# A change to a kernel

A Trainium2 kernel in raw Bass. Each change is traced through the code before it is run; then its result is given, and at the end why.

## The inputs

From the reference program:

~~~python
D_MODEL = 1024
BATCH = 1
SEQ = 512
DEPTH = 1
D_MIX = D_MODEL
D_MLSTM = D_MIX // 2
D_POOL = D_MIX - D_MLSTM
N_MLSTM_HEADS = 4
HEAD_DIM = D_MLSTM // N_MLSTM_HEADS
POOL_WINDOWS = (2, 4, 8, 16)
N_POOL_GROUPS = len(POOL_WINDOWS)
POOL_GROUP_DIM = D_POOL // N_POOL_GROUPS
N_DIRS = 2
N_GATE_COLS = N_DIRS * 2 * N_MLSTM_HEADS
D_IN_PROJ = 4 * D_MLSTM + N_GATE_COLS + D_POOL
D_FF = 4 * D_MODEL
CHUNK = 128
EPS = 1e-6
SSD_EXPAND = 2
D_INNER = SSD_EXPAND * D_MODEL
SSD_HEAD_DIM = 64
SSD_HEADS = D_INNER // SSD_HEAD_DIM
SSD_GROUPS = 4
SSD_HEADS_PER_GROUP = SSD_HEADS // SSD_GROUPS
SSD_STATE = 128
SSD_CONV = 4
SSD_CHUNK = 128
SSD_CONV_DIM = D_INNER + 2 * SSD_GROUPS * SSD_STATE
MLA_HEADS = 16
MLA_Q_LORA = 256
MLA_KV_LORA = 128
MLA_NOPE = 64
MLA_ROPE = 32
MLA_QK_DIM = MLA_NOPE + MLA_ROPE
MLA_V_DIM = 64
MLA_WIDTH = MLA_HEADS * MLA_V_DIM
ROPE_THETA = 10000.0
ATTN_Q_BLOCK = 128
D_FF_2 = 2816
FFN_CONV = 3
NORM_EPS = 1e-6
OFF_Z = D_INNER
def setup_inputs(seed=0):
    out = dict(first_inputs(seed))
    for name, value in second_inputs(seed + 1).items():
        if name != "x":
            out[name + "_2"] = value
    return out
def setup_inputs(seed=0):
    import zlib
    import numpy as np
    out = dict(_drawn_inputs(seed))
    spreads = {}
    factors = {'b_igate': 8.0,
     'g_head': 4.433,
     'norm_mix_g_2': 3.298,
     'conv_ssd_b_2': 4.123,
     'ssd_norm_g_2': 19.63,
     'q_a_norm_g_2': 8.0,
     'kv_a_norm_g_2': 8.0,
     'q_norm_g_2': 8.0,
     'k_norm_g_2': 8.0,
     'gate_b_2': 8.0,
     'norm_ffn_g_2': 11.54,
     'conv_ffn_b_2': 12.9,
     'd_skip_2': 42.096}
    for name, (base, spread) in spreads.items():
        noise = np.random.default_rng([zlib.crc32(name.encode()), seed]).standard_normal(out[name].shape)
        drawn = base * np.exp(spread * noise) if base else spread * noise
        out[name] = __import__('jax').numpy.asarray(drawn.astype(out[name].dtype))
    for name, factor in factors.items():
        out[name] = (out[name] * factor).astype(out[name].dtype)
    return out
~~~

## The kernel

This version passes the check below. Parts that the changes do not touch are left out, as marked.

~~~python
import numpy as np
import concourse.bass as bass
import concourse.mybir as mybir
P = 128
S = 512
D = 1024
KT = D // P
TOK = S // P
EPS = 1e-6
H1, DH = 4, 128
G1 = 36
WINDOWS = (2, 4, 8, 16)
SSD_H, SSD_P, SSD_G, XS_T, BC_T, TAPS = 32, 64, 4, 16, 8, 4
QH, QK, NOPE, ROPE, VD = 16, 96, 64, 32, 64
HU = 8
UP_T, TAPS_F = 22, 3
PAD = 8
SLAB = 16 * P
SLOTS = 3
# ... lines 20 to 37 left out
SLAB0, SLABS, FREED, PLACE, _freed, _freed_wide = {}, {}, {}, [], 0, 2
for _name, _whole, _first, _n in PLAN:
    SLAB0[_name], SLABS[_name] = len(PLACE), _n
    PLACE += range(STORED[_whole] + _first, STORED[_whole] + _first + _n)
    if _name in WIDE:
        FREED[_name], _freed_wide = _freed_wide, _freed_wide + _n
    elif _name not in OWN_BANKS:
        FREED[_name], _freed = _freed, _freed + 2 * _n
# ... lines 46 to 56 left out
def build(nc, x_d, slabs_d, ada_d, cols_d, gate_w_d, pool_w_d, consts_d, inv_d, rope_d, qkg_d, out_d):
# ... lines 58 to 60 left out
    K = 1024
    def at(name, shape, dt, offset):
        return nc.alloc_sbuf_tensor_at(name, [P] + shape, dt, offset=base + offset)
    x = at("x", [KT, S], f32, 0)
    raw = at("raw", [SLOTS, SLAB], f32, 16 * K)
    w_lo = at("w_lo", [SLOTS, SLAB], f32r, 16 * K)
    w_hi = at("w_hi", [SLOTS, SLAB], f32r, 40 * K)
    h = at("h", [2 * KT, S], f32r, 64 * K)
    h_hi, h_lo = h[:, 0:KT, :], h[:, KT:, :]
    A = 96 * K
# ... lines 71 to 95 left out
    ada_chunk = [at(f"ada_chunk_{n}", [2048], f32, place) for n, place in enumerate(ADA_AT)]
    ada_sum = [at(f"ada_sum_{n}", [2048], f32, place) for n, place in enumerate((SUM1, SUM2))]
# ... lines 98 to 129 left out
    h3_hi, h3_lo = h3[:, 0:KT, :], h3[:, KT:, :]
    u4 = at("u4", [2 * KT, S], f32r, A + 32 * K)
    u4_hi, u4_lo = u4[:, 0:KT, :], u4[:, KT:, :]
    xbc = at("xbc", [XS_T + BC_T, S], f32, A)
    qa = at("qa", [3, S], f32, A + 48 * K)
    mz = at("mz", [S], f32, A + 54 * K)
    xdt = at("xdt", [TOK, SSD_H * SSD_P], f32, 64 * K)
    cpad = at("cpad", [2, S + 4], f32, 0)
    cacc = at("cacc", [2, S], f32, 4 * K + 256)
    sm = at("sm", [1280], f32, A + 88 * K)
    p2 = [at(f"p2_{n}", [1280], f32, off) for n, off in enumerate((A + 93 * K, A + 98 * K, 0, 5 * K))]
    drow = at("drow", [4, S], f32, A + 88 * K)
# ... lines 142 to 153 stand in the diff
    ys_hi = at("ys_hi", [XS_T, S], f32r, 64 * K)
    ys_lo = at("ys_lo", [XS_T, S], f32r, A)
    mix = at("mix", [8, S], f32, A + 32 * K)
    gm = at("gm", [8, S], f32, A + 88 * K)
    q2 = at("q2", [QH, S], f32, A + 56 * K)
# ... lines 159 to 162 left out
    tt = [at(f"tt_{n}", [HU, QK], f32, place) for n, place in enumerate((A + 48 * K, A + 51 * K, 80 * K))]
    tsq = [at(f"tsq_{n}", [HU, QK], f32, place) for n, place in enumerate((12 * K, 83 * K))]
# ... lines 165 to 176 left out
    p3 = [at(f"p3_{n}", [1280], f32, place) for n, place in enumerate((80 * K, A + 48 * K))]
# ... lines 178 to 188 left out
    banks = [nc.alloc_psum_tensor(f"bank{n}", [P, S], f32) for n in range(8)]
    sems = {}
    def sem(name):
        if name not in sems:
            sems[name] = nc.alloc_semaphore(name)
        return sems[name]
    def col(name, n=0, first=0, rows=P):
        return cols[first:first + rows, bass.ds(COLS[name] + n, 1)]
# ... lines 197 to 203 left out
        def tell(self, ins, name, value):
            ins.then_inc(sem(name), 1)
            self.eng.wait_ge(sem(name), value)
# ... lines 207 to 238 left out
    sum_banks, z_banks = [banks[n] for n in (3, 4)], [banks[n] for n in (0, 5)]
# ... lines 240 to 242 left out
    def unit_product(eng, n):
        if n % 4 == 3 and n != 11:
            eng.wait_ge(sem("tile_done"), 2 * (UQ_AT + (UKV_AT,))[min(n // 4, 2)] + 2)
# ... lines 246 to 250 left out
    with block:
        @block.sync
        def _(sp):
# ... lines 254 to 258 left out
            for n in range(N_SLABS):
# ... lines 260 to 268 left out
                if n == SLAB0["xbc"] + 1:
                    sp.wait_ge(sem("bank_free_wide"), FREED["ff2b"] + KT)
                    sp.dma_start(spill_x, x[:]).then_inc(sem("x_spilled"), 16)
                if n >= SLOTS:
                    sp.wait_ge(sem("tile_done"), 2 * (n - SLOTS) + 2)
# ... lines 274 to 278 left out
                if n == UKV_AT:
                    sp.dma_start(raw[:, n % SLOTS, :].rearrange("p (c e) -> p c e", c=2),
                                 slabs_d[PLACE[n]:PLACE[n] + 2, :, 0:SLAB // 2].rearrange("c p e -> p c e"))\
                      .then_inc(sem(f"raw_in{n % SLOTS}"), 16)
                else:
                    sp.dma_start(raw[:, n % SLOTS, 0:width(n)], slabs_d[PLACE[n], :, 0:width(n)])\
                      .then_inc(sem(f"raw_in{n % SLOTS}"), 16)
# ... lines 286 to 290 left out
        def _(act):
            do = Steps(act, "act_step")
            n_sq, n_root = 0, 0
            def fn(out, in_, f, **kw):
                return act.activation(out, in_, f, **kw)
            def tile_ready(name, t):
                act.wait_ge(sem("tile_done"), 2 * SLAB0[name] + t + 1)
            def free(ins, name, t):
                do.tell(ins, "bank_free", FREED[name] + t + 1)
            def weight_head(n):
                act.wait_ge(sem(f"raw_in{n % SLOTS}"), 16 * (n // SLOTS) + 16)
                if n >= SLOTS:
                    act.wait_ge(sem("tile_done"), 2 * (n - SLOTS) + 2)
# ... lines 304 to 451 left out
            for half, name in enumerate(("ff1a", "ff1b")):
                for t in range(16):
# ... lines 454 to 456 left out
                    free(fn(relu[:, t % 2, :], banks[t % 2][:], ACT.Relu), name, t)
                    if t % 2:
                        weight_head(SLAB0[name] + t // 2 + 2)
                for n in range(8):
                    weight_head(SLAB0[name.replace("1", "2")] + n + 2)
                    if name == "ff1b":
                        unscaled_head(3, n, h_hi, gain[:, n:n + 1], ("bank_free_wide", FREED["ff2b"]))
# ... lines 464 to 466 left out
            weight_head(SLAB0["xbc"])
            heads(3, place=h3_hi)
            root_copy(2)
            act.wait_ge(sem("bank_free"), FREED["misc"] + 2)
            for t in (2, 3):
                tile_ready("misc", t)
                free(fn(qa[:, t, :] if t < 3 else mz[:], banks[t % 2][:], ACT.Copy), "misc", t)
            weight_head(SLAB0["xbc"] + 1)
# ... lines 475 to 477 left out
            def latent_roots():
                act.wait_ge(sem("latent_mean"), 2)
                for n, width in enumerate((2 * P, P)):
                    do.tell(fn(rs_l[:, n, :], latent_banks[n][:], ACT.Sqrt, scale=D / width, bias=eps), "latent_root", n + 1)
# ... lines 482 to 484 left out
            do(fn(small[0:32, 1:2], col("a_log", 0, 0, 32), ACT.Exp))
            do.tell(fn(drow[0:32, 3, :], drow[0:32, 2, :], ACT.Ln), "dt_ln", 1)
            act.wait_ge(sem("cpad_zeroed"), 1)
            def conv_in(n):
                tile_ready("xbc", n)
                if n >= 2:
                    act.wait_ge(sem("conv_done"), n - 1)
                do(fn(cpad[:, n % 2, TAPS - 1:TAPS - 1 + S], banks[n % 2][:], ACT.Copy))
                free(fn(cacc[:, n % 2, :], banks[n % 2][:], ACT.Identity, scale=col("conv_w", TAPS * n + TAPS - 1), bias=col("conv_b", n)),
                     "xbc", n)
                if n % 2:
                    weight_head(SLAB0["xbc"] + n // 2 + 2)
            def conv_out(n):
                act.wait_ge(sem("conv_done"), n + 1)
                do.tell(fn(xbc[:, n, :], cacc[:, n % 2, :], ACT.Silu), "xbc_ready", n + 1)
            conv_in(0)
            for n in range(XS_T + BC_T):
                if n + 1 < XS_T + BC_T:
                    conv_in(n + 1)
                conv_out(n)
                if n == 5:
                    latent_roots()
                if n == 3:
# ... lines 508 to 521 stand in the diff
                if hd >= 4:
                    act.wait_ge(sem("pv2_done"), TOK * (hd // 2 - 1))
                for j, lo, hi, used in paired(0):
                    if j < TOK - 1:
                        ins = fn(e2[:, used + P:used + hi - lo], sum_banks[hd % 2][:, lo + P:hi], ACT.Exp, bias=shift[:, j, :])
                        if j < TOK - 2:
# ... lines 528 to 530 left out
                for j, lo, hi, used in paired(0):
                    ins = fn(e2[:, used:used + P], clipped[:, hd % 2, lo:lo + P], ACT.Exp, bias=shift[:, j, :])
                    if j != TOK - 2:
                        do(ins)
                    else:
                        do.tell(ins, "e2_made", hd + 1)
# ... lines 537 to 553 stand in the diff
                     "gates", t)
                if t % 2:
                    weight_head(SLAB0["gates"] + t // 2 + 2)
            act.dma_start(rope[:], rope_d).then_inc(sem("rope_in"), 16)
            act.dma_start(qk_g[:], qkg_d).then_inc(sem("rope_in"), 16)
            weight_head(SSD_AT[1] + 1)
            act.wait_ge(sem("gain_turned"), 1)
            do.tell(fn(nope_gain[0:NOPE, :], banks[5][0:NOPE, 0:1], ACT.Copy), "gain_ready", 1)
# ... lines 562 to 564 left out
            def query_in(n):
# ... lines 566 to 569 left out
                do.tell(fn(tt[n % 2][:, :, 0:NOPE], by_head(first, NOPE), ACT.Copy), "unit_taken", n + 1)
# ... lines 571 to 578 left out
            def value_in(n):
                c, tok = n // 4 - 2, n % 4
                do.tell(fn(v2[:, tok, S * c:S * c + S], unit_banks[n % 2][1][:], ACT.Copy), "unit_taken", n + 1)
            def unit_out(n):
                queries, c, tok = n < 8, n // 4 % 2, n % 4
                act.wait_ge(sem("heads_turned"), n + 1)
                for half in range(2):
                    h0 = 8 * c + 4 * half
                    ins = fn((q2 if queries else k2)[0:QK, h0:h0 + 4, P * tok:P * tok + P],
                             turned_banks(n)[half][0:QK, :].rearrange("p (h t) -> p h t", h=4), ACT.Copy,
                             scale=nope_gain if queries else 1.0)
# ... lines 590 to 593 left out
            def unit_root(n):
                act.wait_ge(sem("unit_summed"), n + 1)
                do.tell(fn(stat[:, n % 2, 1, :], stat[:, n % 2, 0, :], ACT.Sqrt, scale=1.0 / QK, bias=eps), "unit_root", n - 7)
            for first, slab in ((0, SSD_AT[3]), (4, SSD_AT[5])):
# ... lines 598 to 607 left out
                if first:
                    act.wait_ge(sem("unit_summed"), 8)
                    do.tell(fn(q_root[:], q_sum[:], ACT.Sqrt, scale=1.0 / QK, bias=eps), "q_root", 1)
# ... lines 611 to 615 left out
            act.wait_ge(sem("tile_done"), 2 * SSD_AT[7] + 2)
# ... lines 617 to 630 left out
            for step in range(QH + 1):
                if step < QH:
# ... lines 633 to 635 left out
                    for i, lo, hi, used in spans(1):
                        act.wait_ge(sem("max_made"), TOK * hd + i + 1)
                        do.tell(fn(p3[hd % 2][:, used:used + hi], banks[i][:, 0:hi], ACT.Exp,
                                   scale=q_scale[:, TOK * (hd // HU) + i, hd % HU:hd % HU + 1],
                                   bias=mx[:, hd % 2, 1, i:i + 1], accum_out=mx[:, hd % 2, 2, i:i + 1]),
                                "p3_made", TOK * hd + i + 1)
                if step:
                    hd = step - 1
                    place = pt[hd % 2]
# ... lines 645 to 661 left out
            act.wait_ge(sem("bank_free"), FREED["upa"] + 2)
# ... lines 663 to 678 left out
        def _(dve):
            do = Steps(dve, "dve_step")
            n_root = 0
            def free(ins, name, t, which="bank_free"):
                do.tell(ins, which, FREED[name] + t + 1)
            def weight_tail(n):
                dve.wait_ge(sem("w_head"), n + 1)
                part = slice(0, width(n))
                do.tell(dve.tensor_tensor(w_lo[:, n % SLOTS, part], raw[:, n % SLOTS, part], w_hi[:, n % SLOTS, part].bitcast(f32),
                                          ALU.subtract), "w_split", n + 1)
            def split(hi, lo, src):
                do(dve.tensor_copy(hi, src))
                return dve.tensor_tensor(lo, src, hi.bitcast(f32), ALU.subtract)
# ... lines 692 to 699 left out
            def add_to_x(name, gate=None, wide=False, total=0, between=None, weighted=None, unscaled=None):
                for m in range(KT):
# ... lines 702 to 704 left out
                    dve.wait_ge(sem("tile_done"), 2 * s + (2 if wide else m % 2 + 1))
                    bank = banks[(2 if wide else 0) + m % 2]
                    if gate is None:
                        ins = dve.tensor_tensor(x[:, m, :], bank[:], x[:, m, :], ALU.add)
                    else:
                        ins = dve.scalar_tensor_tensor(x[:, m, :], bank[:], mod[:, gate + m:gate + m + 1], x[:, m, :],
                                                       ALU.mult, ALU.add)
                    free(ins, name, m, "bank_free_wide" if wide else "bank_free")
                    if total:
# ... lines 714 to 718 left out
                        else:
                            do(dve.tensor_tensor(square, x[:, m, :], x[:, m, :], ALU.mult))
                            if weighted is not None:
                                ins = dve.scalar_tensor_tensor(t0[:], square, weighted[:, m:m + 1], t0[:], ALU.mult, ALU.add)
# ... lines 723 to 726 left out
                            ins = dve.tensor_tensor(acc, acc, square, ALU.add)
# ... lines 728 to 739 left out
            def add_chunk(n):
# ... lines 741 to 744 left out
                else:
                    ins = dve.scalar_tensor_tensor(acc, ada_chunk[n][:], c_act[:, n % KT:n % KT + 1], acc, ALU.mult, ALU.add)
# ... lines 747 to 757 left out
            def modulated(stage, scale, shift=None, place=(h_hi, h_lo), slab=None):
# ... lines 759 to 773 left out
                for k in range(KT):
# ... lines 775 to 778 left out
                    if shift is None:
                        ins = dve.tensor_tensor(place[1][:, k, :], src, head, ALU.subtract)
                    else:
                        ins = dve.scalar_tensor_tensor(place[1][:, k, :], src, mod[:, shift + k:shift + k + 1], head,
# ... lines 783 to 846 left out
            def weighted(n):
                head, back = n // 2, n % 2
                place = p1[:, back, :]
# ... lines 850 to 857 left out
            def normalised(n):
# ... lines 859 to 868 left out
                for t in range(TOK):
                    out, num, scale = hm[:, t, head, :], halves[t // 2][:, t % 2, 0:DH], den_col[:, back, t:t + 1]
                    if back:
                        ins = dve.scalar_tensor_tensor(out, num, scale, out, ALU.mult, ALU.add)
# ... lines 873 to 904 left out
            for head in range(H1):
                scale = head_scale[:, TOK * head:TOK * head + TOK].unsqueeze(2).to_broadcast([P, TOK, DH])
# ... lines 907 to 941 left out
            do(dve.tensor_scalar(square_gain, square_gain, EPS, None, ALU.add))
            for half, (up, down) in enumerate((("ff1a", "ff2a"), ("ff1b", "ff2b"))):
                for t in range(16):
                    dve.wait_ge(sem("bank_free"), FREED[up] + t + 1)
                    do.tell(dve.tensor_tensor(asq[:], relu[:, t % 2, :], relu[:, t % 2, :], ALU.mult), "relu_used",
                            16 * half + t + 1)
                    do.tell(split(a_hi[:, t, :], a_lo[:, t, :], asq[:]), "a_ready", 16 * half + t + 1)
                    if t % 2:
                        weight_tail(SLAB0[up] + t // 2 + 2)
                add_to_x(down, GT2, wide=True, total=2 * half, weighted=square_gain if half else None,
                         unscaled=(3, h_hi, h_lo, lambda m: twice[:, m:m + 1]) if half else None)
            modulated(3, lambda k: twice[:, k:k + 1], place=(h3_hi, h3_lo), slab=SLAB0["misc"])
            def first_tiles(name, places):
                dve.wait_ge(sem("tile_done"), 2 * SLAB0[name] + 2)
                dve.wait_ge(sem("root_copied"), n_root - 2)
                for t in range(2):
                    free(dve.tensor_tensor(places[t], first_banks[t][:], rs[:], ALU.mult), name, t)
            first_tiles("misc", [qa[:, t, :] for t in range(2)])
            weight_tail(SLAB0["xbc"] + 1)
            dve.wait_ge(sem("bank_free"), FREED["misc"] + 4)
            d0, d1, d2, d3 = (drow[0:32, n, :] for n in range(4))
            do(dve.tensor_scalar(d0, mz[0:32, :], col("dt_bias", 0, 0, 32), None, ALU.add))
            do.tell(dve.scalar_tensor_tensor(d1, d0, -1.0, d0, ALU.mult, ALU.min), "dt_negabs", 1)
            dve.wait_ge(sem("dt_exp"), 1)
            do.tell(dve.tensor_scalar(d2, d1, 1.0, None, ALU.add), "dt_onep", 1)
            do(dve.scalar_tensor_tensor(d1, d2, -1.0, d1, ALU.add, ALU.subtract))
# ... lines 968 to 970 left out
            do(dve.tensor_tensor(d3, d3, d1, ALU.subtract))
            do(dve.scalar_tensor_tensor(d0, d0, 0.0, d3, ALU.max, ALU.add))
            do(dve.tensor_scalar(d1, d0, small[0:32, 1:2], -1.0, ALU.mult, ALU.mult))
            do(dve.memset(d2, 1.0))
            do(dve.tensor_tensor_scan(acum[0:32, :], d2, d1, 0.0, ALU.mult, ALU.add))
            dve.wait_ge(sem("acum_zeroed"), 1)
            do(dve.tensor_copy(acum_parts[0:32, :], acum[0:32, :]))
            do(dve.tensor_tensor(acum_parts[32:64, :], acum[0:32, :], acum_parts[0:32, :].bitcast(f32), ALU.subtract))
            do.tell(dve.tensor_scalar(d3, acum[0:32, :], -1.0, None, ALU.mult), "dt_rows", 1)
            def latent(n, first, last):
                dve.wait_ge(sem("latent_root"), n + 1)
                do(dve.reciprocal(rs_l[:, n, :], rs_l[:, n, :]))
                for k in range(first, last):
                    do(dve.scalar_tensor_tensor(qa[:, k, :], qa[:, k, :], col("qa_g", k), rs_l[:, n, :], ALU.mult, ALU.mult))
            def dt_weighted(n):
                quad, tok = n // 4, n % 4
                dve.wait_ge(sem("xs_turned"), n + 1)
                scale = dt_col[:, tok, 8 * quad:8 * quad + 8].unsqueeze(2).to_broadcast([P, 8, SSD_P])
                do.tell(dve.tensor_tensor(xdt[:, tok, S * quad:S * quad + S].rearrange("p (h e) -> p h e", h=8),
                                          banks[2 + n % 2][:].rearrange("p (h e) -> p h e", h=8), scale, ALU.mult),
                        "xdt_made", n + 1)
            for n in range(XS_T + BC_T):
                dve.wait_ge(sem("bank_free"), FREED["xbc"] + n + 1)
                acc, pad = cacc[:, n % 2, :], cpad[:, n % 2, :]
                for tap in range(TAPS - 1):
                    ins = dve.scalar_tensor_tensor(acc, pad[:, tap:tap + S], col("conv_w", TAPS * n + tap), acc,
                                                   ALU.mult, ALU.add)
                    if tap < TAPS - 2:
# ... lines 999 to 1005 stand in the diff
                if n == 13:
                    latent(1, 2, 3)
                if n == 5:
                    dve.wait_ge(sem("dt_col_ready"), 1)
                if n % 2 and 5 <= n < 21:
                    for unit in (n - 5, n - 4):
# ... lines 1012 to 1030 stand in the diff
                    bank, first = score_place(j)
                    dve.wait_ge(sem("s2_done"), 2 * g + (1 if j == 2 else 2))
                    ins = dve.tensor_copy(sm[:, used:used + hi - lo], banks[bank][:, first:first + hi - lo])
                    if j >= 2:
                        do.tell(ins, "s2_taken", 2 * g + j - 1)
                    else:
                        do(ins)
                two, two_more = diagonals(sm, 0)
                keep = keep_up.unsqueeze(1).to_broadcast([P, 2, P])
                do(dve.tensor_tensor(two, two, keep, ALU.mult))
                do(dve.tensor_tensor(two_more, two_more, keep, ALU.mult))
            def weighted_scores(hd):
                dve.wait_ge(sem("e2_made"), hd + 1)
# ... lines 1044 to 1074 stand in the diff
                do.tell(split(qn_hi[:, k, :], qn_lo[:, k, :], qa[:, k, :]), "qn_made", 1 + (k + 1) % 3)
            dve.wait_ge(sem("rope_in"), 32)
            half = ROPE // 2
            cos, sin = rope[:, 0, :, :], rope[:, 1, :, :]
            def gains(keys):
                return (qk_g[:, keys, first:first + half].unsqueeze(1).to_broadcast([P, TOK, half]) for first in (NOPE, NOPE + half))
# ... lines 1081 to 1083 left out
            for keys, table in ((1, k_rope), (0, q_rope)):
# ... lines 1085 to 1089 left out
                if keys:
# ... lines 1091 to 1093 left out
                    do(dve.tensor_reduce(k_sum, squared, AX.X, ALU.add))
# ... lines 1095 to 1097 left out
                    do(dve.tensor_tensor(kr_col[:], table[:, 0, :, :], table[:, 1, :, :], ALU.add))
            def mixed_ssd(m):
                dve.wait_ge(sem("tile_done"), 2 * SSD_AT[m] + 2)
                do.tell(dve.tensor_tensor(mix[:, m, :], mix[:, m, :], banks[2 + m % 2][:], ALU.mult), "bank_free_wide",
                        FREED["ssd_a"] + m + 1)
            def unit_sums(n):
                tok = n % 4
                dve.wait_ge(sem("unit_squared"), n + 1)
                if n < 8:
                    do.tell(dve.tensor_reduce(q_sum[:, n, :], tsq[0][:], AX.X, ALU.add), "unit_summed", n + 1)
                else:
                    do(dve.tensor_reduce(stat[:, n % 2, 0, :], tsq[n % 2][:, :, 0:NOPE], AX.X, ALU.add))
                    do.tell(dve.tensor_scalar(stat[:, n % 2, 0, :], stat[:, n % 2, 0, :], k_sum[:, tok:tok + 1], None, ALU.add),
                            "unit_summed", n + 1)
            def keys_scaled(n):
                tok, scale, place = n % 4, stat[:, n % 2, 2, :], tt[(n - 8) % 3]
                dve.wait_ge(sem("unit_root"), n - 7)
                do(dve.reciprocal(scale, stat[:, n % 2, 1, :]))
                dve.wait_ge(sem("heads_turned"), 8 if n < 11 else n - 2)
                do(dve.tensor_tensor(place[:, :, 0:NOPE], unit_banks[n % 2][0][:].rearrange("p (h e) -> p h e", h=HU),
                                     scale.unsqueeze(2).to_broadcast([P, HU, NOPE]), ALU.mult))
                do.tell(dve.tensor_tensor(place[:, :, NOPE:QK], kr_col[:, tok, :].unsqueeze(1).to_broadcast([P, HU, ROPE]),
                                          scale.unsqueeze(2).to_broadcast([P, HU, ROPE]), ALU.mult), "heads_scaled", n + 1)
            def queries_roped(n):
# ... lines 1122 to 1126 left out
                place = tt[n % 2][:, :, NOPE:QK]
                along, across = (q_rope[:, s, tok, :].unsqueeze(1).to_broadcast([P, HU, ROPE]) for s in range(2))
                do(dve.tensor_tensor(place, raw_rope, along, ALU.mult))
                do(dve.tensor_tensor(turned[:, :, 0:half], raw_rope[:, :, half:], across[:, :, 0:half], ALU.mult))
                do(dve.tensor_tensor(turned[:, :, half:], raw_rope[:, :, 0:half], across[:, :, half:], ALU.mult))
                do.tell(dve.tensor_tensor(place, place, turned[:], ALU.add), "heads_scaled", n + 1)
# ... lines 1133 to 1183 left out
            for m in range(8):
                dve.wait_ge(sem("tile_done"), 2 * SLAB0["mla"] + m + 1)
# ... lines 1186 to 1193 left out
                if m in (4, 5, 6, 7):
                    for k in range(2 * m - 8, 2 * m - 6):
                        do(dve.scalar_tensor_tensor(x[:, k, :], x[:, k, :], col("g_final", k), root_bank[:], ALU.mult, ALU.mult))
            do.tell(dve.memset(mean[:], 1.0 / D), "mean_set", 2)
            do(dve.memset(fpad[:], 0.0))
            add_to_x("wo", total=3, unscaled=(4, u4_hi, u4_lo, lambda m: col("g_ffn2", m)))
            modulated(4, lambda k: col("g_ffn2", k), slab=SLAB0["upa"])
            first_tiles("upa", [fpad[:, m, TAPS_F - 1:TAPS_F - 1 + S] for m in range(2)])
            for up, pairs in (("upa", range(16)), ("upb", range(16, UP_T))):
                for pair in pairs:
                    place = pair - pairs[0]
                    if pair:
                        weight_tail(SLAB0[up] + place + 2)
                    for m in range(2):
                        dve.wait_ge(sem("bank_free"), FREED[up] + 2 * place + m + 1)
                        tile = 2 * pair + m
                        acc, pad = facc[:, m, :], fpad[:, m, :]
                        if pair == 0:
                            do(dve.tensor_scalar(acc, pad[:, TAPS_F - 1:TAPS_F - 1 + S], col("convf_w", TAPS_F * tile + TAPS_F - 1),
                                                 col("convf_b", tile), ALU.mult, ALU.add))
                        for tap in range(TAPS_F - 1):
                            ins = dve.scalar_tensor_tensor(acc, pad[:, tap:tap + S], col("convf_w", TAPS_F * tile + tap),
                                                           acc, ALU.mult, ALU.add)
# ... lines 1217 to 1222 left out
                    do.tell(split(a_hi[:, place, :], a_lo[:, place, :], fa[:]), "fa_made", pair + 1)
                if up == "upa":
                    add_to_x("downa", wide=True)
            for m in range(KT):
                dve.wait_ge(sem("tile_done"), 2 * SLAB0["downb"] + m + 1)
                free(dve.tensor_tensor(x[:, m, :], banks[m % 2][:], x[:, m, :], ALU.add), "downb", m)
                do.tell(dve.tensor_copy(small[:, 2:3], small[:, 0:1]), "x_final", m + 1)
                if m in (1, 3):
                    weight_tail(SLAB0["downb"] + m // 2 + 2)
        @block.gpsimd
        def _(pool):
# ... lines 1234 to 1239 left out
            for g, size in enumerate(WINDOWS):
                pool.wait_ge(sem("bank_free"), FREED["u"] + g + 1)
                do(pool.tensor_tensor(win[:, 0, 1:UW], u[:, g, 0:UW - 1], u[:, g, 1:UW], ALU.add))
                w, reach, margin = 0, 1, 1
                while 2 * reach < size:
                    a0, a1 = margin + reach, UW - margin - reach
                    do(pool.tensor_tensor(win[:, 1 - w, a0:a1], win[:, w, a0 - reach:a1 - reach],
                                          win[:, w, a0 + reach:a1 + reach], ALU.add))
                    margin, w, reach = margin + reach, 1 - w, 2 * reach
                do(pool.tensor_tensor(mixed1[:, g, :], win[:, w, PAD:PAD + S], inv[:, g, :], ALU.mult))
                do.tell(pool.tensor_tensor(mixed1[:, g, :], mixed1[:, g, :], u[:, g, PAD:PAD + S], ALU.subtract), "pooled", g + 1)
            pool.wait_ge(sem("total_ready"), 1)
            do.tell(pool.memset(acum_parts[:].bitcast(f32), 0.0), "acum_zeroed", 1)
            pool.wait_ge(sem("x_spilled"), 16)
# ... lines 1254 to 1265 stand in the diff
                    total = group_total(pair // 4)
                    do.tell(pool.tensor_tensor(total, total, group_square(pair), ALU.add), "square_added", pair - pair // 4)
            for hd in range(QH):
                for i, lo, hi, used in spans(1):
                    if i % 2 == 0:
# ... lines 1271 to 1274 left out
        def _(pe):
            n_sq = 0
            def three(out, w, a, start, stop):
                pe.matmul(out, w[0], a[0], start=start, stop=False)
                pe.matmul(out, w[0], a[1], start=False, stop=False)
                return pe.matmul(out, w[1], a[0], start=False, stop=stop)
            def weights(slab, tile, n=1):
                part = slice(P * tile, P * (tile + n))
                return w_hi[:, slab % SLOTS, part], w_lo[:, slab % SLOTS, part]
            def product(name, hi, lo, kt=KT, slabs=None, stage=None, between=None, made=None):
                wide = name in WIDE
                bank0, which = (2, "bank_free_wide") if wide else (0, "bank_free")
                for n in range(SLABS[name]) if slabs is None else slabs:
                    slab = SLAB0[name] + n
                    if n == 1 and between is not None:
                        between()
                    pe.wait_ge(sem("w_split"), slab + 1)
                    if n == 0 and stage is not None:
                        if FREED[name]:
                            pe.wait_ge(sem("bank_free"), FREED[name])
                        for k in range(KT):
                            pe.wait_ge(sem("h_ready"), KT * (stage - 1) + k + 1)
                            for m in range(2):
                                last = three(banks[m][:], weights(slab, KT * m + k), (hi[:, k, :], lo[:, k, :]), k == 0,
                                             k == KT - 1)
                                if k == KT - 1:
                                    last.then_inc(sem("tile_done"), 1)
                        continue
                    for m in range(1 if wide else 2):
                        t = n if wide else 2 * n + m
                        if FREED[name] + t > 1:
                            pe.wait_ge(sem(which), FREED[name] + t - 1)
                        for k in range(kt):
                            if t == 0 and made is not None:
                                pe.wait_ge(sem(made[0]), made[1] + k + 1)
                            last = three(banks[bank0 + t % 2][:], weights(slab, (16 if wide else KT) * m + k),
                                         (hi[:, k, :], lo[:, k, :]), k == 0, k == kt - 1)
                        last.then_inc(sem("tile_done"), 2 if wide else 1)
# ... lines 1313 to 1330 left out
            def product_from_unscaled(name, u, h, stage, totals):
                slab = SLAB0[name]
                pe.wait_ge(sem("w_split"), slab + 1)
# ... lines 1334 to 1341 left out
                last.then_inc(sem("tile_done"), 2)
                pe.wait_ge(sem("w_split"), slab + 2)
                pe.wait_ge(sem("bank_free"), FREED[name])
                for k in range(KT):
                    pe.wait_ge(sem("h_ready"), KT * (stage - 1) + k + 1)
                    for m in range(2):
                        last = three(banks[m][:], weights(slab + 1, KT * m + k), (h[0][:, k, :], h[1][:, k, :]), k == 0, k == KT - 1)
                        if k == KT - 1:
                            last.then_inc(sem("tile_done"), 1)
# ... lines 1351 to 1370 left out
            def tile(name, t):
                slab, m = SLAB0[name] + t // 2, t % 2
                pe.wait_ge(sem("w_split"), slab + 1)
                pe.wait_ge(sem("bank_free"), FREED[name] + t - 1)
                for k in range(KT):
                    last = three(banks[m][:], weights(slab, KT * m + k), (h_hi[:, k, :], h_lo[:, k, :]), k == 0, k == KT - 1)
                last.then_inc(sem("tile_done"), 1)
            def value_tile(name, m):
                slab = SLAB0[name]
                pe.wait_ge(sem("w_split"), slab + 1)
                pe.wait_ge(sem("bank_free"), FREED[name] + m - 1)
# ... lines 1382 to 1386 left out
                last.then_inc(sem("tile_done"), 1)
# ... lines 1388 to 1397 left out
            pe.wait_ge(sem("w_split"), 1)
            for k in range(KT):
                pe.wait_ge(sem("h_ready"), k + 1)
                gates = three(banks[5][:], (gw_hi[:, k, :], gw_lo[:, k, :]), (h_hi[:, k, :], h_lo[:, k, :]), k == 0, k == KT - 1)
                if k == KT - 1:
                    gates.then_inc(sem("gates_done"), 1)
                for m in range(2):
                    last = three(banks[m][:], weights(0, KT * m + k), (h_hi[:, k, :], h_lo[:, k, :]), k == 0, k == KT - 1)
                    if k == KT - 1:
                        last.then_inc(sem("tile_done"), 1)
# ... lines 1408 to 1448 left out
            pe.wait_ge(sem("bank_free"), FREED["v_0"] + 2)
            broadcast(0)
            pass_scores(0)
            for n in range(2 * H1):
# ... lines 1453 to 1460 left out
                if n + 1 < 2 * H1:
                    if n + 1 == 4:
                        pe.wait_ge(sem("bank_free"), FREED["k_1"] + 2)
# ... lines 1464 to 1482 left out
            for n in range(4):
                slab = SLAB0["out"] + n
                pe.wait_ge(sem("w_split"), slab + 1)
# ... lines 1486 to 1489 left out
                if n == 0:
                    pe.wait_ge(sem("bank_free"), FREED["out"])
                    for k in (4, 5, 6, 7, 0, 1, 2, 3):
                        (hi, lo), at_k = mixed(k)
                        pe.wait_ge(sem("pool_split" if k >= 4 else "y_split"), at_k + 1)
                        for m in range(2):
                            last = three(banks[m][:], weights(slab, KT * m + k), (hi[:, at_k, :], lo[:, at_k, :]), k == 4, k == 3)
                            if k == 3:
                                last.then_inc(sem("tile_done"), 1)
# ... lines 1499 to 1503 left out
                for m in range(2):
                    pe.wait_ge(sem("bank_free"), FREED["out"] + 2 * n + m - 1)
# ... lines 1506 to 1508 left out
                    last.then_inc(sem("tile_done"), 1)
            total_square(1)
            spread_root(1)
            for half in "ab":
                product("ff1" + half, h_hi, h_lo, stage=2 if half == "a" else None)
                product("ff2" + half, a_hi, a_lo, 16, made=("a_ready", 0 if half == "a" else 16))
# ... lines 1515 to 1519 left out
            product_from_unscaled("misc", (h_hi, h_lo), (h3_hi, h3_lo), 3, two_totals)
            def latent_means():
                pe.wait_ge(sem("latent_squares"), 3)
                for n, tiles in enumerate(((0, 1), (2,))):
# ... lines 1524 to 1526 left out
            def turn_inputs(n):
# ... lines 1528 to 1531 left out
                for m in range(4):
                    last = pe.transpose(banks[2 + n % 2][:, P * m:P * m + P], xbc[:, 4 * quad + m, P * tok:P * tok + P], ident)
                last.then_inc(sem("xs_turned"), 1)
            for slab in range(SLABS["xbc"]):
                product("xbc", h3_hi, h3_lo, slabs=(slab,), between=latent_means)
# ... lines 1537 to 1548 left out
            def running_sums(hd):
                if hd >= 2:
                    pe.wait_ge(sem("row_used"), hd - 1)
                pe.matmul(sum_banks[hd % 2][:], pick[:, hd:hd + 1].to_broadcast([P, P]), acum_parts[:], start=True, stop=True)\
                  .then_inc(sem("bc2_done"), 1)
            def group_scores(g):
                pe.wait_ge(sem("xbc_ready"), XS_T + SSD_G + g + 1)
                for j, lo, hi, used in sorted(spans(0), key=lambda block_row: block_row[0] != 2):
                    if g == 0 and j == 0:
                        pe.wait_ge(sem("bank_free"), FREED["xbc"] + XS_T + BC_T)
# ... lines 1559 to 1561 left out
                    last = pe.matmul(banks[bank][:, first:first + hi - lo], xbc[:, XS_T + g, P * j:P * j + P],
                                     xbc[:, XS_T + SSD_G + g, lo:hi], start=True, stop=True)
                    if j >= 2:
                        last.then_inc(sem("s2_done"), 1)
            def z_tile(pair):
                slab, m = SLAB0["z"] + pair // 2, pair % 2
                pe.wait_ge(sem("w_split"), slab + 1)
                if pair != 1:
                    pe.wait_ge(sem("bank_free"), FREED["z"] + pair - 1)
# ... lines 1571 to 1576 stand in the diff
                    pe.wait_ge(sem("ys_made"), pair)
                for nth, (j, lo, hi, used) in enumerate(paired(0)):
                    for half in range(2):
                        hd = 2 * pair + half
                        last = pe.matmul(banks[6][64 * half:64 * half + 64, lo:hi],
                                         xdt[:, j, SSD_P * hd:SSD_P * hd + SSD_P], p2[hd % 4][:, used:used + hi - lo],
                                         start=nth == 0, stop=nth == TOK - 1)
                    last.then_inc(sem("pv2_done"), 1)
            for hd in range(2):
# ... lines 1586 to 1600 stand in the diff
            def group_means(groups):
# ... lines 1602 to 1612 stand in the diff
                  .then_inc(sem("gain_turned"), 1)
            def unit(n):
                queries, tok, c = n < 8, slice(P * (n % 4), P * (n % 4) + P), n // 4 % 2
                slab = UQ_AT[c] if queries else UKV_AT
                slot = slab % SLOTS
                pe.wait_ge(sem("w_split"), slab + 1)
                pe.wait_ge(sem("qn_made"), 3 if queries else 1)
                if n == 0:
                    pe.wait_ge(sem("bank_free"), FREED["gates"] + 16)
# ... lines 1622 to 1631 left out
                for half, (lo, hi) in enumerate(((0, NOPE), (NOPE, wide))):
                    for k in range(kt):
                        kk = k if queries else 2
                        last = three(unit_banks[n % 2][half][:, 0:HU * (hi - lo)], (qn_hi[:, kk, tok], qn_lo[:, kk, tok]),
                                     (columns(w_hi, k, lo, hi), columns(w_lo, k, lo, hi)), k == 0, k == kt - 1)
                if n % 4 == 3 and n != 11:
                    last.then_inc(sem("tile_done"), 2)
                else:
                    last.then_inc(sem("unit_done"), 1)
            def turn_heads(n):
# ... lines 1642 to 1644 left out
                if n == 9:
                    pe.wait_ge(sem("bank_free_wide"), FREED["ssd_a"] + 8)
# ... lines 1647 to 1652 left out
            for t in range(8):
                pe.wait_ge(sem("w_split"), SSD_AT[t] + 1)
                pe.wait_ge(sem("bank_free_wide"), FREED["ssd_a"] + t - 1)
                if t == 1:
                    gain_turn()
                for k in range(16):
                    if t == 0:
                        pe.wait_ge(sem("ys_split"), k + 1)
                    last = three(banks[2 + t % 2][:], weights(SSD_AT[t], k), (ys_hi[:, k, :], ys_lo[:, k, :]), k == 0, k == 15)
                    if k == 15:
                        last.then_inc(sem("tile_done"), 2)
# ... lines 1664 to 1720 left out
            for t in range(4, 2 * SLABS["upa"]):
                slab, m = SLAB0["upa"] + t // 2, t % 2
                pe.wait_ge(sem("w_split"), slab + 1)
                if t >= 6:
                    pe.wait_ge(sem("bank_free"), FREED["upa"] + t - 5)
                for k in range(KT):
                    last = three(up_banks[t // 2][m][:], weights(slab, KT * m + k), (h_hi[:, k, :], h_lo[:, k, :]), k == 0, k == KT - 1)
                last.then_inc(sem("tile_done"), 1)
# ... lines 1729 to 1795 left out
    at = np.arange(P)
# ... lines 1797 to 1815 left out
~~~

## The check

Each version is built for the chip and then run in the instruction-level simulator with its race detector on. The run must end, and the outputs must be finite and agree with the reference within bounds. A version can fail by a data race, a semaphore race, a deadlock, NaN or inf, wrong values, a read of memory that it has not written, or a refusal by the build. The simulator fills memory that was never written with NaN and refuses most reads of bytes that still belong to an earlier tile.

## Change 1, to the kernel above

~~~diff
--- before.py
+++ after.py
@@ -142,12 +142,11 @@
     acum = at("acum", [S], f32, A + 97 * K)
     acum_parts = at("acum_parts", [S], f32r, A + 103 * K)
     nac_col = at("nac_col", [TOK, SSD_H], f32, A + 105 * K)
-    acum_col = at("acum_col", [TOK, SSD_H], f32, 15 * K)
     clipped = at("clipped", [2, S], f32, 10 * K)
     dt_col = at("dt_col", [TOK, SSD_H], f32, A + 105 * K + 512)
     rope = at("rope", [2, TOK, ROPE // 2], f32, A + 105 * K)
     qk_g = at("qk_g", [2, QK], f32, A + 104 * K)
-    zt = at("zt", [S], f32, A + 54 * K)
+    zt = [at(f"zt_{n}", [S], f32, place) for n, place in enumerate((A + 54 * K, 14 * K))]
     rs_g = at("rs_g", [SSD_G, S], f32, A + 97 * K)
     sq_l = at("sq_l", [3, S], f32, 8 * K + 256)
     rs_l = at("rs_l", [2, S], f32, A + 99 * K)
@@ -508,14 +507,13 @@
                     act.wait_ge(sem("dt_turned"), 1)
                     for first, place in ((0, nac_col), (P, dt_col)):
                         do(fn(place[:], banks[4][:, first:first + P].rearrange("p (t g) -> p t g", t=TOK), ACT.Copy))
-                    do(fn(acum_col[:], banks[4][:, 0:P].rearrange("p (t g) -> p t g", t=TOK), ACT.Copy, scale=-1.0))
                     do.tell(fn(kr_col[:], banks[7][:].rearrange("p (t g) -> p t g", t=TOK)[:, :, 64:64 + ROPE], ACT.Copy),
                             "dt_col_ready", 1)
             def half_tanh(pair):
                 act.wait_ge(sem("tile_done"), 2 * SLAB0["z"] + pair + 1)
-                if pair:
-                    act.wait_ge(sem("z_used"), pair)
-                do.tell(fn(zt[:], z_banks[pair % 2][:], ACT.Tanh, scale=0.5), "z_tanh", pair + 1)
+                if pair >= 2:
+                    act.wait_ge(sem("z_used"), pair - 1)
+                do.tell(fn(zt[pair % 2][:], z_banks[pair % 2][:], ACT.Tanh, scale=0.5), "z_tanh", pair + 1)
             def exponentials(hd):
                 act.wait_ge(sem("diag_clipped"), hd + 1)
                 e2, shift = p2[hd % 4], nac_col[:, :, hd:hd + 1]
@@ -537,17 +535,23 @@
             for hd in range(2):
                 exponentials(hd)
             for pair in range(XS_T):
+                half_tanh(pair)
                 if pair + 1 < XS_T:
                     for hd in (2 * pair + 2, 2 * pair + 3):
                         exponentials(hd)
-                half_tanh(pair)
                 if pair % 2:
                     weight_head(SLAB0["z"] + pair // 2 + 2)
-            for g in range(SSD_G):
+            def group_root(g):
                 act.wait_ge(sem("group_mean"), g + 1)
                 do.tell(fn(rs_g[:, g, :], group_banks[g][:], ACT.Sqrt, bias=eps), "group_root", g + 1)
+            for g in range(SSD_G - 1):
+                group_root(g)
             for t in range(16):
+                if t == 2:
+                    group_root(SSD_G - 1)
                 tile_ready("gates", t)
+                if t == 0:
+                    act.wait_ge(sem("bank_free"), FREED["gates"])
                 if t >= 12:
                     act.wait_ge(sem("ys_split"), 4 * (t - 11))
                 free(fn(mix[:, t, :] if t < 8 else gm[:, t - 8, :], banks[t % 2][:], ACT.Sigmoid, bias=col("gate_b", t)),
@@ -999,7 +1003,7 @@
                         do(ins)
                     else:
                         do.tell(ins, "conv_done", n + 1)
-                if n % 2:
+                if n % 2 and n < XS_T + BC_T - 1:
                     weight_tail(SLAB0["xbc"] + n // 2 + 2)
                 if n == 9:
                     latent(0, 0, 2)
@@ -1012,19 +1016,20 @@
                         dt_weighted(unit)
             def gate(pair):
                 dve.wait_ge(sem("z_tanh"), pair + 1)
-                free(dve.scalar_tensor_tensor(zt[:], zt[:], 1.0, z_banks[pair % 2][:], ALU.add, ALU.mult), "z", pair)
+                free(dve.scalar_tensor_tensor(zt[pair % 2][:], zt[pair % 2][:], 1.0, z_banks[pair % 2][:], ALU.add, ALU.mult), "z", pair)
             def gated_pair(pair):
                 y = xbc[:, pair, :]
                 dve.wait_ge(sem("pv2_done"), TOK * (pair + 1))
                 do.tell(dve.scalar_tensor_tensor(y, y, col("d_skip", pair), banks[6][:], ALU.mult, ALU.add), "ys_made", pair + 1)
-                do.tell(dve.scalar_tensor_tensor(y, zt[:], 0.5, y, ALU.mult, ALU.mult), "z_used", pair + 1)
+                do.tell(dve.scalar_tensor_tensor(y, zt[pair % 2][:], 0.5, y, ALU.mult, ALU.mult), "z_used", pair + 1)
             def diag_clipped(hd):
                 dve.wait_ge(sem("bc2_done"), hd + 1)
                 if hd >= 2:
                     dve.wait_ge(sem("e2_made"), hd - 1)
-                do.tell(dve.tensor_tensor(clipped[:, hd % 2, :].rearrange("p (j t) -> p j t", j=TOK),
-                                          sum_banks[hd % 2][:].rearrange("p (j t) -> p j t", j=TOK),
-                                          acum_col[:, :, hd:hd + 1].to_broadcast([P, TOK, P]), ALU.min), "diag_clipped", hd + 1)
+                do.tell(dve.scalar_tensor_tensor(clipped[:, hd % 2, :].rearrange("p (j t) -> p j t", j=TOK),
+                                                 nac_col[:, :, hd:hd + 1].to_broadcast([P, TOK, P]), -1.0,
+                                                 sum_banks[hd % 2][:].rearrange("p (j t) -> p j t", j=TOK),
+                                                 ALU.mult, ALU.min), "diag_clipped", hd + 1)
             do.tell(dve.memset(mean[:], 1.0 / (4 * P)), "mean_set", 1)
             def masked_scores(g):
                 for j, lo, hi, used in sorted(paired(0), key=lambda block_row: block_row[0] != 2):
@@ -1044,31 +1049,36 @@
                 do.tell(dve.tensor_tensor(p2[hd % 4][:], p2[hd % 4][:], sm[:], ALU.mult), "p2_made", hd + 1)
             for hd in range(2):
                 diag_clipped(hd)
+            weight_tail(SLAB0["z"] + 1)
             masked_scores(0)
             for hd in range(2):
                 weighted_scores(hd)
+            diag_clipped(2)
             for pair in range(XS_T):
                 if pair + 1 < XS_T:
-                    for hd in (2 * pair + 2, 2 * pair + 3):
-                        diag_clipped(hd)
+                    diag_clipped(2 * pair + 3)
                 if pair:
                     gated_pair(pair - 1)
+                gate(pair)
+                if pair % 2 == 0 and pair:
+                    weight_tail(SLAB0["z"] + pair // 2 + 1)
                 if pair % 4 == 3 and pair + 1 < XS_T:
                     masked_scores(pair // 4 + 1)
                 if pair + 1 < XS_T:
-                    for hd in (2 * pair + 2, 2 * pair + 3):
-                        weighted_scores(hd)
-                gate(pair)
+                    weighted_scores(2 * pair + 2)
+                    if pair + 2 < XS_T:
+                        diag_clipped(2 * pair + 4)
+                    weighted_scores(2 * pair + 3)
             gated_pair(XS_T - 1)
+            weight_tail(SLAB0["gates"] + 1)
             for g in range(SSD_G):
                 dve.wait_ge(sem("group_root"), g + 1)
                 do(dve.reciprocal(rs_g[:, g, :], rs_g[:, g, :]))
                 for k in range(4 * g, 4 * g + 4):
-                    do(dve.scalar_tensor_tensor(zt[:], xbc[:, k, :], col("ssd_g", k), rs_g[:, g, :], ALU.mult, ALU.mult))
-                    do.tell(split(ys_hi[:, k, :], ys_lo[:, k, :], zt[:]), "ys_split", k + 1)
-                if g == 0:
-                    dve.wait_ge(sem("w_split"), SLAB0["gates"] + 2)
-                weight_tail(SLAB0["gates"] + g + 2)
+                    do(dve.scalar_tensor_tensor(zt[0][:], xbc[:, k, :], col("ssd_g", k), rs_g[:, g, :], ALU.mult, ALU.mult))
+                    do.tell(split(ys_hi[:, k, :], ys_lo[:, k, :], zt[0][:]), "ys_split", k + 1)
+                    if k % 4 == 1:
+                        weight_tail(SLAB0["gates"] + g + 2)
             for n in range(SSD_G, 8):
                 weight_tail(SLAB0["gates"] + n + 2)
             for k in (2, 0, 1):
@@ -1254,12 +1264,6 @@
             pool.wait_ge(sem("h_scaled"), 3 * KT)
             do.tell(pool.memset(cpad[:], 0.0), "cpad_zeroed", 1)
             for pair in range(XS_T):
-                if pair % 2:
-                    n = SLAB0["z"] + pair // 2 + 2
-                    pool.wait_ge(sem("w_split"), n)
-                    pool.wait_ge(sem("w_head"), n + 1)
-                    do.tell(pool.tensor_tensor(w_lo[:, n % SLOTS, :], raw[:, n % SLOTS, :], w_hi[:, n % SLOTS, :].bitcast(f32),
-                                               ALU.subtract), "w_split", n + 1)
                 pool.wait_ge(sem("z_used"), pair + 1)
                 do(pool.tensor_tensor(group_square(pair), xbc[:, pair, :], xbc[:, pair, :], ALU.mult))
                 if pair % 4:
@@ -1571,6 +1575,13 @@
                 for k in range(KT):
                     last = three(z_banks[pair % 2][:], weights(slab, KT * m + k), (h3_hi[:, k, :], h3_lo[:, k, :]), k == 0, k == KT - 1)
                 last.then_inc(sem("tile_done"), 1)
+            def gates_tile(t):
+                slab, m = SLAB0["gates"] + t // 2, t % 2
+                pe.wait_ge(sem("w_split"), slab + 1)
+                pe.wait_ge(sem("bank_free"), FREED["gates"] + t - 1)
+                for k in range(KT):
+                    last = three(banks[m][:], weights(slab, KT * m + k), (h3_hi[:, k, :], h3_lo[:, k, :]), k == 0, k == KT - 1)
+                last.then_inc(sem("tile_done"), 1)
             def pair_values(pair):
                 pe.wait_ge(sem("p2_made"), 2 * pair + 2)
                 if pair:
@@ -1586,15 +1597,22 @@
                 running_sums(hd)
             z_tile(0)
             group_scores(0)
+            z_tile(1)
             for hd in (2, 3):
                 running_sums(hd)
             for pair in range(XS_T):
-                if pair + 1 < XS_T:
-                    z_tile(pair + 1)
+                if pair:
+                    if pair + 1 < XS_T:
+                        z_tile(pair + 1)
+                    else:
+                        gates_tile(0)
+                    if pair + 2 < XS_T:
+                        running_sums(2 * pair + 4)
                 pair_values(pair)
                 if pair + 2 < XS_T:
-                    for hd in (2 * pair + 4, 2 * pair + 5):
-                        running_sums(hd)
+                    if pair == 0:
+                        running_sums(4)
+                    running_sums(2 * pair + 5)
                 if pair % 4 == 2 and pair + 2 < XS_T:
                     group_scores(pair // 4 + 1)
             pe.wait_ge(sem("mean_set"), 1)
@@ -1602,11 +1620,11 @@
                 for g in groups:
                     pe.wait_ge(sem("square_added"), 3 * (g + 1))
                     pe.matmul(group_banks[g][:], mean[:], group_total(g), start=True, stop=True).then_inc(sem("group_mean"), 1)
-            def last_means():
-                group_means([SSD_G - 1])
             group_means(range(SSD_G - 1))
-            pe.wait_ge(sem("bank_free"), FREED["gates"])
-            product("gates", h3_hi, h3_lo, between=last_means)
+            gates_tile(1)
+            group_means([SSD_G - 1])
+            for t in range(2, 2 * SLABS["gates"]):
+                gates_tile(t)
             def gain_turn():
                 pe.wait_ge(sem("gain_made"), 1)
                 pe.transpose(banks[5][0:QK, 0:P], q_rope[:, 0, 0:QK // ROPE, :].rearrange("p a e -> p (a e)"), ident)\
~~~

### Trace

1. The diff, hunk by hunk.
 - Allocations: `acum_col` (15K) goes. `zt` becomes two 2 KiB buffers, at A+54K and 14K.
 - ACT: the `acum_col` copy goes. `half_tanh` uses `zt[pair % 2]` and waits `z_used` at pair-1.
 - ACT loop: the tanh moves before the exponentials. `group_root(3)` moves to gates t=2, and t=0 gains a `bank_free` wait.
 - DVE conv loop: the last `weight_tail` is dropped.
 - DVE: `gate`, `gated_pair` and `diag_clipped` are rewritten (`nac_col` times -1, then min). The loop is reordered, takes over the z weight tails, and the gates tails move.
 - Pool: the z weight tails go, with their `w_split` and `w_head` waits.
 - PE: `gates_tile` is new, `z_tile(1)` comes earlier, `running_sums` is staggered, and the gates product is unrolled.

2. Space at 14K. `zt[1]` covers 14K to 16K; `raw` begins at 16K.
 - `clipped` covers 10K to 14K, and `p2[2]`, `p2[3]` cover 0 to 10K, so these are disjoint.
 - `sq_l` covers 8K+256 to 14K+256 and overlaps by 256 bytes. Is it still read? `latent_means` on PE reads it in the xbc phase. `half_tanh(1)` waits `tile_done` for z tile 1, a later matmul, and matmuls complete in order. Closed.
 - `tsq[0]` covers 12K to 15K and belongs to the unit phase. PE's `unit` waits `qn_made`, told by DVE after `gated_pair(15)`. Closed.
 - The `x` contents are guarded by `x_spilled` before `cpad_zeroed`.
 - The addresses of `kr_col`, `group_square` and `group_total` are in lines left out. No printed line puts them at 14K.

3. `zt` rotation. Tanh(P) writes `zt[P%2]` after `z_used` P-1, told by `gated_pair(P-2)`, the last reader of that buffer. Tanh(2) waits 1, from `gated_pair(0)`; tanh(15) waits 14, from `gated_pair(13)`. `gate(P)` waits `z_tanh` P+1. After the loop `zt[0]` was last used by `gated_pair(14)` on the same engine, with tells in between. `zt[0]` shares bytes with `mz`, read by DVE in the dt prologue long before. Closed.

4. `diag_clipped`. Operands are `nac_col` (SBUF, broadcast), immediate -1.0 and one PSUM bank. The Trainium skill on PSUM allows at most one PSUM tensor input, which holds here. `acum_col` was the same bank 4 columns at scale -1, so `nac_col * -1` has the same value. `nac_col` is copied by ACT before the `dt_col_ready` tell, and DVE waits for that at n=5. `rope` lands on the same bytes only after ACT's gates loop, past the `ys_split` waits. Closed.

5. `w_split` sequence, with Z = `SLAB0["z"]` = xbc+12. The conv loop now ends at n=21 with tail xbc+12 = Z. Then comes Z+1 before `masked_scores(0)`; pairs 2,4,…,14 give Z+2…Z+8 (= gates+0); after the loop gates+1; k=1,5,9,13 give gates+2…+5; then n=4..7 give +6…+9. No number is skipped or doubled, and only DVE increments. The heads are Z+1 in `conv_in(23)` and Z+2…Z+9 at odd pairs 1…15. Closed.

6. Does the main loop cycle?
 - Start: PE `running_sums` 0,1; z0; scores 0; z1; sums 2,3. DVE clips 0,1, weights 0,1, clips 2. `diag_clipped(2)` needs `e2_made` 1. ACT gives it after `diag_clipped(0)`.
 - Pair 0: DVE clips 3, gates 0, weights 2, then `diag_clipped(4)` waits `bc2_done` 5. PE issues sums(4) after `pair_values(0)`, which needs only `p2_made` 2, already given; `row_used` 3 comes from exponentials(2), which needs clip 2. Progress.
 - Middle, p=7: PE z(8) needs `bank_free` FREED+7 (gate 6) and slab Z+4, whose tail is at DVE pair 6. Sums(18) needs `row_used` 17 from exponentials(16). That needs clip 16 (DVE pair 6) and `pv2_done` 28 (pair 6 done). `pair_values(7)` needs weighted 15 (DVE pair 6) and `ys_made` 7 (DVE pair 7 after clip 17). Clip 17 needs sums(17), issued in PE pair 6. No cycle.
 - `masked_scores(1)` at pair 3 comes after weighted(7) at pair 2 and before weighted(8), so `sm` is not overwritten early. `group_scores(1)` is issued at PE pair 2.
 - End, p=14: z(15), `pair_values(14)`, no sums(32). DVE pair 14 makes 30 and 31. PE pair 15: `gates_tile(0)`, then `pair_values(15)`.

7. Gates banks. `gates_tile(0)` waits FREED["gates"]-1, which is gate(14), the last reader of bank 0. `gates_tile(1)` waits gate(15), which follows the last score reads. Could a group mean share bank 0 or 1? The old code wrote those two banks right after means 0 to 2 with no root wait, and wrote mean 3 right after tiles 0 and 1. Such sharing would have collided already on the old order. If mean 3 takes bank 5, gate(15) is already awaited by tile 1. Closed as far as the printed lines go.

8. `bank_free` with two incrementers. Tile 0 may be ready before gate(15). ACT's added `act.wait_ge(sem("bank_free"), FREED["gates"])` orders all DVE z increments before ACT's first gates increment. No semaphore race.

9. Overlays in the gates phase. `mix[0]`, `mix[1]` cover `xbc[16]`, `xbc[17]` and are now written before root 3. Score reads of them precede `group_mean` on PE's queue. Group totals or squares might lie there; their places are left out. Totals 0 and 1 would be consumed by means 0 and 1, and `mix[2]`, `mix[3]` are written only after root 3. `gm[4..7]` over `rs_g` stays behind `ys_split` 4, 8, 12, 16.

10. Gates deadlock. The tail gates+2 at k=1 needs its head at ACT t=1, hence tile 1, which uses slab gates+0 (tail at pair 14). Head +3 at t=3 needs tiles 2,3 from slab gates+1, split before the g loop. Root 3 at t=2 needs `square_added` 12, from `z_used` 16, told before that loop. Tail +5 at k=13 needs the head at t=7, whose tiles use slab gates+3, split at k=5. t=12 needs `ys_split` 4, reached long before. It drains.

11. Weighing. Every wait has a producer that does not depend on it, weight numbering is unbroken, and arithmetic is equivalent. The riskiest new access is tanh(1) into 14K to 16K. `sq_l` is closed there by the z tile wait; the remaining doubt is hidden placements. The forecast is a pass.

Verdict before the run: it passes the check (chance of passing: 82 in 100).

### Result

The version passed the check. It also gave the right result on a Trainium2 chip.

## Why change 1 passed

A near version failed with a semaphore race:

~~~text
SemaphoreRace: Activation (I-2093) increments semaphore 140:bank_free from 104 to 105 and is not ordered after DVE (I-5210)'s wait for it >= 104, which can be met by DVE (I-5208) (incremented it to 104) and also by this update: on hardware the wait may pass after either.
~~~

From that version to this one:

~~~diff
--- before.py
+++ after.py
@@ -551,4 +551,6 @@
                     group_root(SSD_G - 1)
                 tile_ready("gates", t)
+                if t == 0:
+                    act.wait_ge(sem("bank_free"), FREED["gates"])
                 if t >= 12:
                     act.wait_ge(sem("ys_split"), 4 * (t - 11))
~~~

The place most easily broken is the handover of `bank_free` from DVE to ACT between the z and gates phases. The removed PE line `pe.wait_ge(sem("bank_free"), FREED["gates"])` stood before the whole gates product, so no gates tile could finish before gate(15) had counted. Now `gates_tile(0)` waits only `FREED["gates"] - 1`, which gate(14) gives. ACT could then evacuate tile 0 and increment while gate(15) was still running.

The near version's message shows this. ACT's update from 104 to 105 was unordered against a DVE wait for 104, likely the one inside gate(15)'s own `tell`. 104 fits `FREED["gates"]`, although the plan that fixes it is left out. An early ACT increment could satisfy that wait, or the wait in `gates_tile(1)`, in gate(15)'s place.

The lines that differ are `if t == 0:` and `act.wait_ge(sem("bank_free"), FREED["gates"])`. Before ACT's first gates increment, only DVE's z increments can bring the count there, so 104 means that gate(15) is complete. The deciding rule is the message's: a wait must not be reachable by alternative, unordered increments.

The other reordered parts also hold. `zt` alternates behind `z_used`, and the weight tails run without a gap after Pool's share was removed.

The trace in hindsight. The forecast was right. Step 8 decided it: it saw that tile 0 can be ready before gate(15) and named the ACT wait that separates the two incrementers. Step 11 ranked tanh(1) as the riskiest access, whereas the near run points at step 8's handover. Steps 2, 7 and 9 rested partly on left-out lines: the places of `kr_col`, the group squares and totals, and the group banks. The simulator pass settles those overlay doubts for the checker, and the correct chip result agrees with it.

To carry over. When a consumer's wait is loosened so that the next phase starts one tile early, check whether a second engine can increment the shared counting semaphore before the first engine's last increment, and find the wait that orders them.
